# A change to a kernel

A Trainium2 kernel in Tile. Each change is traced through the code before it is run; then its result is given, and at the end why.

## The inputs

From the reference program:

~~~python
D_MODEL = 1024
BATCH = 1
SEQ = 128
DEPTH = 2
DEC_BATCH = 1
DEC_SEQ = 512
PAST_LEN = 128
GRID_W = 64
W_A = D_MODEL // 2
N_POOL_GROUPS = 4
POOL_GROUP = W_A // N_POOL_GROUPS
POOL_HALF = (1, 2, 4, 8)
N_HEADS_B = 8
HEAD_DIM_B = (D_MODEL // 2) // N_HEADS_B
W_B = N_HEADS_B * HEAD_DIM_B
WIN_H = 8
WIN_W = 16
W_C = D_MODEL // 2
W_D = D_MODEL // 2
CONV_C = 3
CONV_D = 31
N_EVEN = (DEPTH + 1) // 2
N_ODD = DEPTH // 2
IN_EVEN = 2 * W_A + 4 * W_B
IN_ODD = 4 * W_C + 3 * W_D
EPS = 1e-6
kernel_name = "hybrid_pool_natten_conv_dit_step"
_drawn_inputs = setup_inputs
def setup_inputs(seed: int = 0) -> dict:
    key = jax.random.key(seed)
    ks = jax.random.split(key, 24)
    nrm = lambda k, s: jax.random.normal(k, s, jnp.float32)
    D = D_MODEL
    return {
        "x_prompt": nrm(ks[0], (BATCH, SEQ, D)),
        "x_sample": nrm(ks[1], (DEC_BATCH, DEC_SEQ, D)),
        "cache_k": nrm(ks[2], (DEC_BATCH, N_EVEN, N_HEADS_B, PAST_LEN, HEAD_DIM_B)),
        "cache_v": nrm(ks[3], (DEC_BATCH, N_EVEN, N_HEADS_B, PAST_LEN, HEAD_DIM_B)),
        "c": nrm(ks[4], (DEC_BATCH, D)),
        "c_ctx": nrm(ks[5], (D,)),
        "norm_g": 1.0 + 0.02 * nrm(ks[6], (DEPTH, D)),
        "w_mod": 0.5 * D ** -0.5 * nrm(ks[7], (DEPTH, D, 3 * D)),
        "b_mod": 0.02 * nrm(ks[8], (DEPTH, 3 * D)),
        "w_in_even": D ** -0.5 * nrm(ks[9], (N_EVEN, D, IN_EVEN)),
        "w_pool": POOL_GROUP ** -0.5 * nrm(ks[10], (N_EVEN, N_POOL_GROUPS, POOL_GROUP, POOL_GROUP)),
        "pool_scale": 1.0 + 0.1 * nrm(ks[11], (N_EVEN, W_A)),
        "rpb": 0.1 * nrm(ks[12], (N_EVEN, N_HEADS_B, 2 * WIN_H - 1, 2 * WIN_W - 1)),
        "w_out_even": (W_A + W_B) ** -0.5 * nrm(ks[13], (N_EVEN, W_A + W_B, D)),
        "w_in_odd": D ** -0.5 * nrm(ks[14], (N_ODD, D, IN_ODD)),
        "conv_c": CONV_C ** -0.5 * nrm(ks[15], (N_ODD, CONV_C, W_C)),
        "conv_d": CONV_D ** -0.5 * nrm(ks[16], (N_ODD, CONV_D, W_D)),
        "conv_d_b": 0.02 * nrm(ks[17], (N_ODD, W_D)),
        "ln_g": 1.0 + 0.02 * nrm(ks[18], (N_ODD, W_D)),
        "ln_b": 0.02 * nrm(ks[19], (N_ODD, W_D)),
        "w_out_odd": (W_C + W_D) ** -0.5 * nrm(ks[20], (N_ODD, W_C + W_D, D)),
        "final_g": 1.0 + 0.02 * nrm(ks[21], (D,)),
    }
def setup_inputs(seed=0):
    import zlib
    import numpy as np
    out = dict(_drawn_inputs(seed))
    spreads = {}
    factors = {'cache_k': 6.021,
     'cache_v': 5.076,
     'norm_g': 2.86,
     'pool_scale': 3.759,
     'rpb': 64.0,
     'conv_d_b': 26.039,
     'ln_g': 64.0,
     'ln_b': 64.0,
     'final_g': 7.36}
    for name, (base, spread) in spreads.items():
        noise = np.random.default_rng([zlib.crc32(name.encode()), seed]).standard_normal(out[name].shape)
        drawn = base * np.exp(spread * noise) if base else spread * noise
        out[name] = __import__('jax').numpy.asarray(drawn.astype(out[name].dtype))
    for name, factor in factors.items():
        out[name] = (out[name] * factor).astype(out[name].dtype)
    return out
~~~

## The kernel

This version passes the check below. Parts that the changes do not touch are left out, as marked.

~~~python
from contextlib import ExitStack
from functools import partial
import numpy as np
import concourse.bacc as bacc
import concourse.bass as bass
import concourse.tile as tile
from concourse import mybir
from concourse.bass_utils import run_bass_kernel_spmd
from concourse.masks import make_identity
F32 = mybir.dt.float32
F32R = mybir.dt.float32r
BF16 = mybir.dt.bfloat16
AF = mybir.ActivationFunctionType
ALU = mybir.AluOpType
ET = mybir.EngineType
AX = mybir.AxisListType
P = 128
D = 1024
NK = 8
TP = 128
TS = 512
T = TP + TS
H0 = 384
# ... lines 24 to 31 stand in the diff
HD = 64
EPS = 1e-6
# ... lines 34 to 39 stand in the diff
SMALL = [
    ("norm_g", 2 * NK), ("b_mod", 2 * 3 * NK), ("pool_scale", 4), ("conv_c", 4 * 3),
    ("conv_d", 4 * 31), ("conv_d_b", 4), ("ln_g", 4), ("ln_b", 4), ("final_g", NK), ("mask_i", 32), ("mask_e", 2),
]
OFF = {}
_o = 0
for _n, _s in SMALL:
    OFF[_n] = (_o, _o + _s)
    _o += _s
NSMALL = _o
def build(nc, tc, ctx, a):
    V, S, G, PE = nc.vector, nc.scalar, nc.gpsimd, nc.tensor
    PS = bass.MemoryType.PSUM
    const = ctx.enter_context(tc.tile_pool(name="const", bufs=1))
    hpool = ctx.enter_context(tc.tile_pool(name="hpool", bufs=1))
    opool = ctx.enter_context(tc.tile_pool(name="opool", bufs=16))
    wpool = ctx.enter_context(tc.tile_pool(name="wpool", bufs=4))
    cond = const.tile([P, 2 * NK], F32, name="cond")
    small = const.tile([P, NSMALL], F32, name="small")
    def sm(name):
        lo, hi = OFF[name]
        return small[:, lo:hi]
    def view(t, off, dims):
        return bass.AP(tensor=t.tensor, offset=t.offset + off, ap=[list(t.ap[0])] + [list(d) for d in dims])
    def two(t, n):
        return t.rearrange("p (a b) -> p a b", b=n)
    conds = const.tile([P, NK, 32], F32, name="conds")
    G.memset(conds, 0.0)
    eps = const.tile([P, 1], F32, name="eps")
    G.memset(eps, EPS)
    eps2 = const.tile([P, 1], F32, name="eps2")
    ones = const.tile([P, P], F32, name="ones")
    G.memset(ones, 1.0 / D)
    warm = ones.bitcast(BF16)
    sel = const.tile([P, 4, P], F32, name="sel")
    G.memset(sel, 0.0)
    for g in range(4):
        G.memset(sel[32 * g:32 * g + 1, g, :], 1.0)
# ... lines 78 to 80 left out
    G.tensor_tensor(view(fold, 0, [[2, 2], [1, 2]]), view(ident, 0, [[32, 2], [1, 2]]), view(ident, 64, [[32, 2], [1, 2]]),
                    op=ALU.add)
    mod = [const.tile([P, 3, NK, 2], F32, name=f"mod{l}") for l in range(2)]
# ... lines 84 to 86 left out
    def behind(op, prev):
        tc.add_manual_dep(op.ins, prev.ins.name,
                          mybir.DependencyInfo(mybir.DependencyClass.NoSync, mybir.DependencyReason.DATA), reason="order")
    pins = []
    roots = []
    def split(hi, lo, src):
        op = S.copy(hi, src)
        for prev in pins:
            behind(op, prev)
        V.tensor_tensor(lo, src, hi.bitcast(F32), op=ALU.subtract)
    def dma_w(src, eng=S):
        raw = wpool.tile([P, D], F32, name="w_raw", bufs=2)
        eng.dma_start(raw, src)
        return raw
    def split_w(raw):
        hi = wpool.tile([P, D], F32R, name="w_hi")
        lo = wpool.tile([P, D], F32R, name="w_lo")
        split(hi, lo, raw)
        return hi, lo
    order = [a["w_in_even"][m] for m in (4, 0, 5, 1, 6, 2, 7, 3)]
    order += [a["w_v"][:, k * D:(k + 1) * D] for k in range(4)]
    order += [a["w_in_even"][m + i] for i in range(4) for m in (8, 12)] + [a["w_in_even"][23]]
    order += [a["w_out_even"][m] for m in range(NK)]
    order += [a["w_in_odd"][m] for m in (20, 16, 21, 17, 22, 18, 23, 19)]
# ... lines 111 to 120 stand in the diff
        live.append(ready.pop(0))
        if more:
            ahead()
        return live[-1]
    def ahead_behind(op):
        pins.append(op)
        ahead()
        pins.clear()
    def mm_k(ps, w, x_hi, x_lo, k, first, last, hs_=(0, 1)):
        hi, lo = w
        ks = slice(k * P, (k + 1) * P)
        trips = ((hi, x_hi), (hi, x_lo), (lo, x_hi))
        for i, (ww, xx) in enumerate(trips):
            for hf in hs_:
                t0, t1 = HALVES[hf]
                PE.matmul(ps[:, PB + t0:PB + t1], ww[:, ks], xx[k][:, t0:t1],
                          start=(first and i == 0), stop=(last and i == 2))
    def mtile(pool, x_hi, x_lo, more=True):
        w = next_w(len(live), more)
        ps = pool.tile([P, 1024], F32, name="mm")
# ... lines 141 to 143 left out
    def full(ps):
        return ps[:, PB:PB + T]
    def ps_sample(ps):
        return view(ps, PB, [[384, 2], [1, 256]])
    def ps_prompt(ps):
        return ps[:, PB + 256:PB + 384]
    def tok_sample(t):
        return view(t, 0, [[384, 2], [1, 256]])
    SEGS = ((0, slice(256, 384)), (1, None))
    def seg_view(t, seg):
        return tok_sample(t) if seg is None else t[:, seg]
    def stat_add(stat, acc, n, on, first, last):
        w = n // 4
        for g in range(4):
            PE.matmul(stat[32 * g:32 * g + 32, 0:w], on[:, 0:32], acc[:, g * w:(g + 1) * w], start=first, stop=last,
                      tile_position=(0, 32 * g))
    def rsqrt_bcast(stat, rs, bc, n, scale=1.0):
        w = n // 4
        roots.append(S.activation(rs[:, 0:w], stat[:, 0:w], AF.Sqrt, bias=eps, scale=scale))
        op = V.reciprocal(rs[:, 0:w], rs[:, 0:w])
        for g in range(4):
            PE.matmul(bc(g, w), sel[:, g, :], rs[:, 0:w], start=True, stop=True)
        return op
    bm = [sm("b_mod").rearrange("p (l j k) -> p l j k", l=2, j=3)[:, l] for l in range(2)]
    ng = [sm("norm_g").rearrange("p (l k) -> p l k", l=2)[:, l] for l in range(2)]
    def mod_scale(l, k0, n):
        V.scalar_tensor_tensor(hs[l][:, k0:k0 + n, :], mod[l][:, 1, k0:k0 + n, :], 1.0,
                               ng[l][:, k0:k0 + n].unsqueeze(2).broadcast_to([P, n, 2]), op0=ALU.add, op1=ALU.mult)
    def make_h(l, k, xr, tmp):
        h = tmp.tile([P, T], F32, name="h32")
        for c, seg in SEGS:
            S.activation(seg_view(h, seg), seg_view(xr, seg), AF.Identity, bias=mod[l][:, 0, k, c:c + 1],
                         scale=hs[l][:, k, c:c + 1])
        S.copy(h_hi[k], h)
        return h
    w_in = a["w_in_even"]
    gb = [None] * 4
    ga = [None] * 4
    def silu_gb(ps, name):
        t = opool.tile([P, T], F32, name=name, tag="o")
        S.activation(t, full(ps), AF.Silu)
        return t
    def natural(t, mh):
        return view(t, 32 * mh, [[8, 4], [GW, 8], [1, 8]])
    def grouped(ps, mh):
        return view(ps, PB + 384 * mh, [[64, 4], [8, 8], [1, 8]])
    def silu_ga(ps, name):
        t = opool.tile([P, T], F32, name=name, tag="o")
        for mh in range(2):
            S.activation(natural(t, mh), grouped(ps, mh), AF.Silu)
        S.activation(t[:, TS:T], ps_prompt(ps), AF.Silu)
        return t
    modc = ExitStack()
    modp = modc.enter_context(tc.tile_pool(name="modp", bufs=2, side="right"))
# ... lines 198 to 203 stand in the diff
        if len(wts) < len(todo):
            wt = modp.tile([P, D], F32, name="wt")
            nc.sync.dma_start(wt, a["w_modT"][todo[len(wts)]])
            wts.append(wt)
    def fill_mod(n):
        for _ in range(min(n, len(todo))):
            dma_wt()
# ... lines 211 to 218 stand in the diff
                if j == 1:
                    mod_scale(l, 0, NK)
    pmm = ctx.enter_context(tc.tile_pool(name="pmm", bufs=2, space=PS))
    with ExitStack() as st:
        sp = st.enter_context(tc.tile_pool(name="start", bufs=1))
        tmp = st.enter_context(tc.tile_pool(name="starttmp", bufs=2))
        pp = st.enter_context(tc.tile_pool(name="startps", bufs=1, space=PS))
        st.enter_context(tc.manual_schedule(engines={ET.PE, ET.Activation, ET.DVE, ET.SP}))
        wm_f = a["w_mod"]
        def load_mod(d, n=2):
            for j in range(n):
                t = tmp.tile([P, NK, P], F32, name="wm", bufs=11)
                nc.sync.dma_start(t.rearrange("p k n -> p (k n)"), wm_f[len(wms) % 2, d])
                wms.append(t)
# ... lines 233 to 241 left out
        raws.append(dma_w(w_in[21], nc.sync))
# ... lines 243 to 246 left out
        def keep_warm(n):
            for _ in range(n):
                PE.matmul(bc[:, 0:256], warm[:, 0:P], warm, start=True, stop=True)
        S.activation(conds[:, :, 0:2], two(cond, 2), AF.Silu)
        S.activation(eps2, conds[:, 0, 2:3], AF.Sqrt, bias=eps)
# ... lines 252 to 260 left out
        bc2 = two(bc, 512)[:, :, 0:320]
        S.activation(rs, mtr[:, 0:160], AF.Sqrt, bias=eps)
        V.reciprocal(rs, rs)
        keep_warm(6)
        def mod_rows(d):
            acc = macc()
            for k in range(NK):
                for j in range(2):
                    g = 2 * (k % 2) + j
                    PE.matmul(acc[32 * g:32 * g + 32, 0:P], conds[:, k, :], wms[2 * d + j][:, k, :],
# ... lines 271 to 274 left out
        def mod_fin(d, rows):
            PE.matmul(mtr[:, 384:388], rows, fold, start=True, stop=True)
            V.tensor_tensor(mod[0][:, 0:2, d, :], two(mtr[:, 384:388], 2),
                            bm[0][:, 0:2, d].unsqueeze(2).broadcast_to([P, 2, 2]), op=ALU.add)
            mod_scale(0, d, 1)
        def xr(k):
            V.tensor_tensor(two(xk[k], 320), two(xk[k], 320), bc2 if k < 2 else two(r0, 320), op=ALU.mult)
# ... lines 282 to 284 left out
        def lo(k):
            V.tensor_tensor(h_lo[k], h32[k], h_hi[k].bitcast(F32), op=ALU.subtract)
        def warm_up(n):
            for _ in range(n):
                PE.matmul(mtr[:, 160:288], warm[:, 0:P], warm[:, 0:P], start=True, stop=True)
        rows = mod_rows(0)
        for g in range(4):
            PE.matmul(bc[:, (g // 2) * 512 + (g % 2) * 160:(g // 2) * 512 + (g % 2 + 1) * 160], sel[:, g, :], rs,
# ... lines 293 to 295 left out
        first = [split_w(raws[0])]
        load_mod(2, 1)
        raws.append(dma_w(w_in[22], nc.sync))
# ... lines 299 to 301 left out
        fps = [pmm.tile([P, 1024], F32, name="mm") for _ in range(2)]
# ... lines 303 to 313 left out
        first.append(split_w(raws[1]))
# ... lines 315 to 319 left out
        S.copy(two(r0, 320), bc2)
        fps.append(pp.tile([P, 1024], F32, name="mm"))
# ... lines 322 to 325 left out
        first.append(split_w(raws[2]))
# ... lines 327 to 331 left out
        cb = a["condb"]
        nc.sync.dma_start(condb, bass.AP(tensor=cb.tensor, offset=cb.offset, ap=[[0, P], [1, 2 * D]]))
        dma_wt()
        raws.append(dma_w(order.pop(0), nc.sync))
# ... lines 336 to 342 left out
        for k in range(2, NK):
# ... lines 344 to 347 left out
            if k == NK - 2:
                ready.append(split_w(raws[3]))
# ... lines 350 to 353 left out
            if k == 4:
                S.activation(condb, condb, AF.Silu)
# ... lines 356 to 358 left out
        for i in range(3):
            gb[i] = silu_gb(fps[i], f"gb{i}")
    attc = ExitStack()
    att = attc.enter_context(tc.tile_pool(name="att", bufs=2))
    ctxv = att.tile([P, 512], F32, name="ctxv", bufs=1)
    vt = att.tile([P, 5, 512], F32, name="vt", bufs=1)
    NB = 2
    bias = [att.tile([P, 1280], F32, name=f"bias{j}", bufs=1) for j in range(NB)]
    mps = ExitStack()
    ps_s = mps.enter_context(tc.tile_pool(name="ps_s", bufs=2, space=PS))
    ps_t = mps.enter_context(tc.tile_pool(name="ps_t", bufs=1, space=PS))
    ps_o = mps.enter_context(tc.tile_pool(name="ps_o", bufs=1, space=PS))
    mixc = ExitStack()
    mix = mixc.enter_context(tc.tile_pool(name="mix", bufs=2))
    rf = a["rpb"]
    for j in range(NB):
# ... lines 375 to 407 stand in the diff
    nc.sync.dma_start(wp, a["w_pool"])
    def pool_mixer(g):
        half = (1, 2, 4, 8)[g]
        u = mix.tile([P, UW], F32, name="u", bufs=1)
        inv = mix.tile([P, T], F32, name="inv", bufs=1)
        iv = a["inv"][g]
        nc.sync.dma_start(inv, bass.AP(tensor=iv.tensor, offset=iv.offset, ap=[[0, P], [1, T]]))
        for z in (slice(0, U0), slice(U0 + TS, U1), slice(U1 + TP, UW)):
            G.memset(u[:, z], 0.0)
        ps = mtile(pmm, h_hi, h_lo, False)
        for mh in range(2):
            S.copy(natural(u[:, U0:U0 + TS], mh), grouped(ps, mh))
        op = S.copy(u[:, U1:U1 + TP], ps_prompt(ps))
        ahead_behind(op)
        cur, w = u, 1
        while w < 2 * half:
            nx = mix.tile([P, UW], F32, name="ub", bufs=2)
            V.tensor_tensor(nx[:, 0:UW - 2 * w + 1], cur[:, 0:UW - 2 * w + 1], cur[:, w:UW - w + 1], op=ALU.add)
            cur, w = nx, 2 * w
        p = mix.tile([P, T], F32, name="pp")
        for j, (c, seg) in enumerate(SEGS):
            o, n = ((U1, TP), (U0, TS))[j]
            pv, ivv = seg_view(p, seg), seg_view(inv, seg)
            wsum, uu = cur[:, o - half:o - half + n], u[:, o:o + n]
            if seg is None:
                wsum, uu = two(wsum, 256), two(uu, 256)
            V.tensor_tensor(pv, wsum, ivv, op=ALU.mult)
            V.tensor_tensor(pv, pv, uu, op=ALU.subtract)
        return p
    def pool_out(g, p):
        ps = pmm.tile([P, 1024], F32, name="mm")
        for t0, t1 in HALVES:
            PE.matmul(ps[:, PB + t0:PB + t1], wp[:, g, :], p[:, t0:t1], start=True, stop=True)
        ao = mix.tile([P, T], F32, name="ao", bufs=1)
        sc = sm("pool_scale")[:, g:g + 1]
        V.scalar_tensor_tensor(tok_sample(ao), ps_sample(ps), sc, two(ga[g][:, 0:TS], 256), op0=ALU.mult, op1=ALU.mult)
        V.scalar_tensor_tensor(ao[:, 256:384], ps_prompt(ps), sc, ga[g][:, TS:T], op0=ALU.mult, op1=ALU.mult)
        hi = opool.tile([P, T], F32R, name="o_hi", tag="o")
        lo = opool.tile([P, T], F32R, name="o_lo", tag="o")
        split(hi, lo, ao)
        o_hi[g], o_lo[g] = hi, lo
    o_hi = [None] * NK
    o_lo = [None] * NK
    fill_mod(FILL_P[0])
    pend = None
    for g in range(4):
        ga[g] = silu_ga(mtile(pmm, h_hi, h_lo), f"ga{g}")
        fill_mod(FILL_P[1 + 2 * g])
        p = pool_mixer(g)
# ... lines 457 to 462 stand in the diff
    vps.append(pmm.tile([P, 1024], F32, name="mm")[:, 0:512])
    vsl = [slice(0, 128), slice(128, 256), slice(384, 512), slice(512, 640), slice(256, 384)]
    for k2 in range(4):
        fill_mod(FILL_V[k2])
        hi, lo = next_w(len(live))
        for k in (2 * k2, 2 * k2 + 1):
            whi, wlo = (t[:, (k % 2) * 512:(k % 2) * 512 + 512] for t in (hi, lo))
            for c in range(5):
                for n, (xx, ww) in enumerate(((h_hi, whi), (h_hi, wlo), (h_lo, whi))):
                    PE.matmul(vps[c], xx[k][:, vsl[c]], ww, start=(k == 0 and n == 0), stop=(k == NK - 1 and n == 2))
        if k2 == 1:
            pool_out(*pend)
    for c in range(5):
        S.copy(vt[:, c, :], vps[c])
    nc.sync.dma_start(a["out_v"], vt[:, 4, :])
    nc.sync.dma_start(ctxv, a["cache_v"])
# ... lines 479 to 537 stand in the diff
        sume = atp.tile([P, 2], F32, name="sume2")
        sn = atp.tile([P, 256], F32, name="snp", bufs=1)
        s2 = two(sn, P)
        spp = [ps_s.tile([P, 512], F32, name="ps_s") for _ in range(2)]
        for hh in range(2):
            PE.matmul(spp[hh][:, 0:P], c["q32"][HR[hh]], c["k32"][HR[hh]], start=True, stop=True)
            V.tensor_reduce(mx[:, hh:hh + 1], spp[hh][:, 0:P], axis=AX.X, op=ALU.max)
        V.tensor_scalar(mx, mx, -1.0, None, op0=ALU.mult)
        for hh in range(2):
            S.activation(s2[:, hh, :], spp[hh][:, 0:P], AF.Exp, bias=mx[:, hh:hh + 1], scale=1.0,
                         accum_out=sume[:, hh:hh + 1])
        rc = atp.tile([P, 2], F32, name="rc2")
        V.reciprocal(rc, sume)
        V.tensor_tensor(s2, s2, rc.unsqueeze(2).broadcast_to([P, 2, P]), op=ALU.mult)
        c["snp"] = sn
    def flip(pool, sn, n, name="pt"):
# ... lines 554 to 560 stand in the diff
        c = st_[i]
        if b == 0:
            c["po"] = ps_o.tile([P, 512], F32, name="ps_o")
        keys = ((0, 1, -1), (1, -1, 2), (-1, 2, 3), (0, -1, 3))[b]
        for n, k in enumerate(keys):
            for hh in range(2):
                h = 2 * i + hh
                vv = (ctxv if k < 0 else vt[:, k, :])[:, h * HD:(h + 1) * HD]
                PE.matmul(c["po"][HR[hh], b * P:(b + 1) * P], vv, c["pts"][b][hh][:, n * P:(n + 1) * P],
                          start=(n == 0), stop=(n == 2))
    def values_prompt(i):
        c = st_[i]
        pop = ps_s.tile([P, 512], F32, name="ps_s")
        for hh in range(2):
            h = 2 * i + hh
            PE.matmul(pop[HR[hh], 0:P], vt[:, 4, h * HD:(h + 1) * HD], c["ptp"][:, hh * P:(hh + 1) * P], start=True,
                      stop=True)
        popc = atp.tile([P, P], F32, name="popc", bufs=1)
        S.copy(popc, pop[:, 0:P])
        c["popc"] = popc
    def gate_b(i):
        c = st_[i]
        po = c["po"]
        bo = atp.tile([P, T], F32, name="bo", bufs=1)
        V.tensor_tensor(bo[:, 256:384], c["popc"], gb[i][:, 256:384], op=ALU.mult)
        for rh in range(2):
            r0_ = 32 * rh
            for m0 in (1, 4):
                V.tensor_tensor(view(bo, 384 * rh + 8 * m0, [[8, 3], [GW, 4], [1, 8]]),
                                view(po, 64 * (m0 - 1) + r0_, [[64, 3], [8, 4], [1, 8]]),
                                view(gb[i], 64 * m0 + (128 if m0 > 3 else 0) + r0_, [[64, 3], [8, 4], [1, 8]]), op=ALU.mult)
            V.tensor_tensor(view(bo, 384 * rh, [[56, 2], [GW, 4], [1, 8]]),
                            view(po, 384 + r0_, [[64, 2], [8, 4], [1, 8]]),
                            view(gb[i], r0_, [[576, 2], [8, 4], [1, 8]]), op=ALU.mult)
        hi = opool.tile([P, T], F32R, name="o_hi", tag="o")
        lo = opool.tile([P, T], F32R, name="o_lo", tag="o")
        split(hi, lo, bo)
        o_hi[4 + i], o_lo[4 + i] = hi, lo
# ... lines 599 to 623 stand in the diff
            if k < NK - 1:
                yield
        gb3_in(ps)
        yield
# ... lines 628 to 687 stand in the diff
    lp = ctx.enter_context(tc.tile_pool(name="lp", bufs=2))
    pl3 = ctx.enter_context(tc.tile_pool(name="pl3", bufs=1, space=PS))
    pst = ctx.enter_context(tc.tile_pool(name="pst", bufs=1, space=PS))
    class Rot:
        n = 1
        def tile(self, *args, **kw):
            self.n += 1
            return (pl3 if self.n % 3 == 2 else pmm).tile(*args, **kw)
    pl = Rot()
    x2 = [lp.tile([P, T], F32, name=f"x2_{k}", bufs=1) for k in range(NK)]
    def reload_x(m):
# ... lines 699 to 702 left out
    def finish(l, m, ps, res, hs_):
        g = mod[l][:, 2, m, :]
        out = x2[m]
        if len(hs_) == 2:
            segs = ((0, ps_prompt(ps), out[:, 256:384], res[:, 256:384]),
                    (1, ps_sample(ps), tok_sample(out), tok_sample(res)))
        elif hs_[0] == 0:
            segs = tuple((c, ps[:, PB + a0:PB + a1], out[:, a0:a1], res[:, a0:a1]) for c, a0, a1 in ((0, 256, 384), (1, 0, 256)))
        else:
            segs = ((1, ps[:, PB + H0:PB + T], out[:, H0:T], res[:, H0:T]),)
        for c, p_, o_, r_ in segs:
            V.scalar_tensor_tensor(o_, p_, g[:, c:c + 1], r_, op0=ALU.mult, op1=ALU.add)
# ... lines 715 to 719 left out
        if m == NK - 1:
            return sq, V.tensor_tensor(sq, out[:, t0:t1], out[:, t0:t1], op=ALU.mult)
        S.activation(sq, out[:, t0:t1], AF.Square)
        V.tensor_tensor(accs[:, t0:t1], accs[:, t0:t1], sq, op=ALU.add)
# ... lines 724 to 728 left out
        return bc[:, 0:t1 - t0], op
    NG = 3
    def out_proj(l, res_of, emit):
        if not early:
            live.clear()
            ws = [next_w() for _ in range(3)]
            early.extend(pl.tile([P, 1024], F32, name="mm") for _ in ws)
            for ks in (range(4), range(4, NK)):
                for w, ps in zip(ws, early):
                    for k in ks:
                        mm_k(ps, w, o_hi, o_lo, k, k == 0, k == NK - 1)
# ... lines 740 to 746 stand in the diff
        res = [res_of(m) for m in ms]
        pss = [pl.tile([P, 1024], F32, name="mm") for _ in ms]
        later = []
        for hf, (t0, t1) in enumerate(HALVES):
            for n, m in enumerate(ms):
                if m == NK - 1:
                    for step in later[:-2]:
                        step()
                    later = later[-2:]
                for k in range(NK):
                    mm_k(pss[n], ws[n], o_hi, o_lo, k, k == 0, k == NK - 1, (hf,))
# ... lines 758 to 761 left out
            if l == 1 and hf == 1:
                spare = pl.tile([P, 1024], F32, name="mm")
                for _ in range(18):
                    PE.matmul(spare[:, 0:128], warm[:, 0:P], warm[:, 0:P], start=True, stop=True)
# ... lines 766 to 769 left out
            if later:
                with tc.issue_after(op.ins):
                    later.pop(0)()
            bc, op = norm_half(hf, stat, sq, bc)
            if later:
                with tc.issue_after(op.ins):
                    for step in later:
                        step()
            if l == 1 and hf == 0:
                later = emit(0, bc)
            else:
                for step in emit(hf, bc):
                    step()
    def emit_h(hf, bc):
        t0, t1 = HALVES[hf]
        def step(k):
            xr = lp.tile([P, H0], F32, name="xr2")
            segs = ((1, 0, 256), (0, 256, 384)) if hf == 0 else ((1, H0, T),)
            for c, a0, a1 in segs:
                b0, b1 = a0 - t0, a1 - t0
                V.scalar_tensor_tensor(xr[:, b0:b1], x2[k][:, a0:a1], hs[1][:, k, c:c + 1], bc[:, b0:b1],
                                       op0=ALU.mult, op1=ALU.mult)
            for c, a0, a1 in segs:
                S.activation(h_hi[k][:, a0:a1], xr[:, a0 - t0:a1 - t0], AF.Identity, bias=mod[1][:, 0, k, c:c + 1])
            for c, a0, a1 in segs:
                V.scalar_tensor_tensor(h_lo[k][:, a0:a1], xr[:, a0 - t0:a1 - t0], mod[1][:, 0, k, c:c + 1],
                                       h_hi[k][:, a0:a1].bitcast(F32), op0=ALU.add, op1=ALU.subtract)
        return [partial(step, k) for k in range(NK)]
# ... lines 798 to 800 left out
    fill_mod(99)
    modc.close()
    lq = ctx.enter_context(tc.tile_pool(name="lq", bufs=2))
    gl = [lq.tile([P, GWD], F32, name=f"gl{i}", bufs=1) for i in range(4)]
    G1 = PADC + TS + PADC
    for i in range(4):
        for z in (slice(0, PADC), slice(PADC + TS, G1), slice(G1 + TP, GWD)):
            G.memset(gl[i][:, z], 0.0)
    def glu(i, psb, psa):
        sg = lq.tile([P, T], F32, name="sg", tag="tmp")
        sig = S.activation(sg, full(psb), AF.Sigmoid)
        V.tensor_tensor(two(gl[i][:, PADC:PADC + TS], 256), ps_sample(psa), tok_sample(sg), op=ALU.mult)
        V.tensor_tensor(gl[i][:, G1:G1 + TP], ps_prompt(psa), sg[:, 256:384], op=ALU.mult)
        return sig
    lead = (20, 16, 21)
    live.clear()
    ws = [next_w() for _ in lead]
    lps = [pl.tile([P, 1024], F32, name="mm") for _ in lead]
# ... lines 819 to 823 left out
    pins.append(glu(0, lps[0], lps[1]))
    ps = mtile(pl, h_hi, h_lo)
    pins.clear()
# ... lines 827 to 830 left out
    cc = sm("conv_c").rearrange("p (i w) -> p i w", w=3)
# ... lines 832 to 838 left out
    CW = 1 + TS + 1 + TP + 1
    for i in range(4):
        psc = mtile(pl, h_hi, h_lo)
        cs = lq.tile([P, T], F32, name="cs", tag="tmp")
        S.copy(cs, full(psc))
        pc = lq.tile([P, CW], F32, name="pc", bufs=1)
        for z in (0, TS + 1, CW - 1):
            G.memset(pc[:, z:z + 1], 0.0)
        psx = mtile(pl, h_hi, h_lo)
        V.tensor_tensor(two(pc[:, 1:1 + TS], 256), ps_sample(psx), tok_sample(cs), op=ALU.mult)
        V.tensor_tensor(pc[:, 2 + TS:2 + T], ps_prompt(psx), cs[:, 256:384], op=ALU.mult)
        c3 = lq.tile([P, CW - 2], F32, name="c3", bufs=1)
        S.activation(c3, pc[:, 0:CW - 2], AF.Copy, scale=cc[:, i, 0:1])
        for w in (1, 2):
            V.scalar_tensor_tensor(c3, pc[:, w:w + CW - 2], cc[:, i, w:w + 1], c3, op0=ALU.mult, op1=ALU.add)
        psg = mtile(pl, h_hi, h_lo)
        sgc = lq.tile([P, T], F32, name="sgc", tag="tmp")
        S.activation(sgc, full(psg), AF.Silu)
        psb = mtile(pl, h_hi, h_lo)
        co = lq.tile([P, T], F32, name="co", tag="tmp")
        V.tensor_tensor(co, full(psb), sgc, op=ALU.mult)
        V.tensor_tensor(tok_sample(co), tok_sample(co), two(c3[:, 0:TS], 256), op=ALU.mult)
        V.tensor_tensor(co[:, 256:384], co[:, 256:384], c3[:, TS + 1:T + 1], op=ALU.mult)
        put_o(i, co)
    def gate_d(i):
        psg = mtile(pl, h_hi, h_lo)
        gd[i] = opool.tile([P, T], F32, name="gd", tag="o")
        S.activation(gd[i], full(psg), AF.Silu)
    for i in range(3):
        gate_d(i)
    cd = sm("conv_d").rearrange("p (i w) -> p i w", w=31)
    cv = []
    for i in range(4):
        z = lp.tile([P, TG], F32, name="cv", tag=f"cv{i}", bufs=1)
        V.tensor_scalar(z, gl[i][:, 0:TG], cd[:, i, 0:1], sm("conv_d_b")[:, i:i + 1], op0=ALU.mult, op1=ALU.add)
        for w in range(1, 31):
            V.scalar_tensor_tensor(z, gl[i][:, w:w + TG], cd[:, i, w:w + 1], z, op0=ALU.mult, op1=ALU.add)
        cv.append(z)
    GH = ((0, TG // 2), (TG // 2, TG))
    def total(name, parts):
        acc = lq.tile([P, TG], F32, name="lnacc", bufs=1)
        V.tensor_tensor(acc, parts[0], parts[1], op=ALU.add)
        V.tensor_tensor(acc, acc, parts[2], op=ALU.add)
        V.tensor_tensor(acc, acc, parts[3], op=ALU.add)
# ... lines 883 to 885 left out
    for t0, t1 in GH:
        ps = pst.tile([P, 512], F32, name="bc")
        PE.matmul(ps[:, 0:t1 - t0], ones, mu[:, t0:t1], start=True, stop=True)
        for i in range(4):
            V.scalar_tensor_tensor(cv[i][:, t0:t1], ps[:, 0:t1 - t0], -2.0, cv[i][:, t0:t1], op0=ALU.mult, op1=ALU.add)
# ... lines 891 to 893 left out
    for t0, t1 in GH:
# ... lines 895 to 899 left out
        for i in range(4):
            V.tensor_tensor(cv[i][:, t0:t1], cv[i][:, t0:t1], bc[:, 0:t1 - t0], op=ALU.mult)
    for i in range(4):
        zd = lq.tile([P, TG], F32, name="zd", tag="tmp")
        S.activation(zd, cv[i], AF.Silu, bias=sm("ln_b")[:, i:i + 1], scale=sm("ln_g")[:, i:i + 1])
        do = lq.tile([P, T], F32, name="do", tag="tmp")
        V.tensor_tensor(tok_sample(do), two(zd[:, 0:TS], 256), tok_sample(gd[i]), op=ALU.mult)
        V.tensor_tensor(do[:, 256:384], zd[:, TS + PADC:TS + PADC + TP], gd[i][:, 256:384], op=ALU.mult)
        put_o(4 + i, do)
    def emit_y(hf, bc):
        t0, t1 = HALVES[hf]
        n = t1 - t0
        if hf == 0:
            ys = [lq.tile([P, 2, H0], F32, name="y", bufs=4) for _ in range(4)]
        else:
            ys = [two(lq.tile([P, GWD], F32, name="y1", tag=f"gl{i}", bufs=1)[:, 0:2 * n], n) for i in range(4)]
        def step(m):
            y = ys[m // 2]
            V.scalar_tensor_tensor(y[:, m % 2, 0:n], x2[m][:, t0:t1], sm("final_g")[:, m:m + 1], bc,
                                   op0=ALU.mult, op1=ALU.mult)
# ... lines 920 to 923 left out
        return [partial(step, m) for m in range(NK)]
# ... lines 925 to 930 left out
def kernel(x_prompt, x_sample, cache_k, cache_v, c, c_ctx, norm_g, w_mod, b_mod, w_in_even, w_pool, pool_scale,
           rpb, w_out_even, w_in_odd, conv_c, conv_d, conv_d_b, ln_g, ln_b, w_out_odd, final_g):
    A = {k: np.asarray(v) for k, v in locals().items()}
# ... lines 934 to 949 left out
    arr["condb"] = np.ascontiguousarray(np.stack([A["c_ctx"], A["c"].reshape(-1)]))
# ... lines 951 to 954 left out
    flip = A["rpb"][0][:, ::-1, ::-1].reshape(NH, RB)
    z = np.zeros((NH, 32), f)
    arr["rpb"] = np.ascontiguousarray(np.concatenate([z, flip, np.zeros((NH, RBW - 32 - RB), f)], axis=1))
    arr["w_pool"] = np.ascontiguousarray(A["w_pool"][0].transpose(1, 0, 2))
    inv = np.zeros((4, T), f)
    for g, half in enumerate((1, 2, 4, 8)):
        cnt = []
        for t in (TS, TP):
            pos = np.arange(t)
            cnt.append(1.0 / (np.clip(pos + half, 0, t) - np.clip(pos - half, 0, t)))
# ... lines 965 to 968 left out
    mask_i = np.where((j >= cl) & (j < cl + 16), 0.0, NEG).astype(f)
    mask_e = np.where(np.arange(P)[:, None] // 64 == np.arange(2)[None, :], 0.0, NEG).astype(f)
    small = {
# ... lines 972 to 976 left out
        "ln_b": vec(A["ln_b"].reshape(-1)), "final_g": vec(A["final_g"]), "mask_i": mask_i, "mask_e": mask_e,
    }
    arr["small"] = np.ascontiguousarray(np.concatenate([small[n] for n, _ in SMALL], axis=1))
# ... lines 980 to 984 left out
    for n, s in (("y", (P, NK, T)), ("k", (4, P, TP)), ("v", (P, 512))):
# ... lines 986 to 992 left out
    k = r["out_k"].reshape(NH, HD, TP).transpose(0, 2, 1)
    v = r["out_v"].reshape(TP, NH, HD).transpose(1, 0, 2)
    return (yp[None], ys[None], np.ascontiguousarray(k)[None, None], np.ascontiguousarray(v)[None, None])
~~~

## The check

Each version is built for the chip and then run in the instruction-level simulator with its race detector on. The run must end, and the outputs must be finite and agree with the reference within bounds. A version can fail by a data race, a semaphore race, a deadlock, NaN or inf, wrong values, a read of memory that it has not written, or a refusal by the build. The simulator fills memory that was never written with NaN and refuses most reads of bytes that still belong to an earlier tile. Tile gives a tile its slot at its first write; tiles of one tag take their slots in the order in which the code first writes them, while other ready work may be reordered; a deadlock over slots is found when the kernel is built.

## Change 1, to the kernel above

~~~diff
--- before.py
+++ after.py
@@ -24,8 +24,7 @@
 PB = 128
 HALVES = ((0, H0), (H0, T))
 AHEAD = 2
-FILL = ((1, 1, 2), (2, 0, 1), (1, 1, 1), (1, 2, 2))
-FILL_P, FILL_V, FILL_O = (2, 1, 1, 1, 1, 1, 0, 1, 0), (2, 2, 2, 2), (2, 2, 2, 2, 2, 2, 2)
+FILL_P, FILL_V, FILL_O = (2, 1, 1, 1, 1, 1, 0, 1, 0), (2, 2, 2, 2), (1, 1, 1)
 GW = 64
 ROWS = 8
 NH = 8
@@ -34,6 +33,8 @@
 NEG = -1e30
 RB = 15 * 31
 RBW = 576
+STEPS = ((1, 2, 1), (1, 2, 1), (1, 2, 1), (1, 2, 1)) + ((1, 2, 1), (1, 2, 1), (1, 2, 1), (1, 1, 1)) * 2
+STEPS += ((1, 1, 1), (1, 1, 0), (1, 1, 0), (1, 1, 1))
 PADC = 15
 TG = TP + PADC + TS + 1
 UPAD = 8
@@ -111,10 +112,13 @@
     order += [a["w_in_odd"][m + i] for i in range(4) for m in (4, 8, 12, 0)]
     order += [a["w_in_odd"][m] for m in range(24, 28)]
     order += [a["w_out_odd"][m] for m in range(NK)]
-    ready, live = [], []
+    ready, live, pre = [], [], []
+    def prefetch():
+        while order and len(pre) < 2:
+            pre.append(dma_w(order.pop(0), nc.sync))
     def ahead():
-        while order and len(live) + len(ready) < 4 and len(ready) < AHEAD:
-            ready.append(split_w(dma_w(order.pop(0))))
+        while (order or pre) and len(live) + len(ready) < 4 and len(ready) < AHEAD:
+            ready.append(split_w(pre.pop(0) if pre else dma_w(order.pop(0))))
     def next_w(free=0, more=True):
         del live[:free]
         ahead()
@@ -198,6 +202,7 @@
     condb = modp.tile([P, 2, D], F32, name="condb", bufs=1)
     junk = modp.tile([P, D], BF16, name="junk", bufs=1)
     wts = []
+    by_hand = []
     todo = [(0, 2, d) for d in range(NK)] + [(1, j, d) for j in (1, 0, 2) for d in range(NK)]
     done = {}
     def dma_wt():
@@ -211,8 +216,10 @@
             l, j, d = todo.pop(0)
             wt = wts.pop(0)
             for c in range(2):
-                tc.keep_in_program_order(V.scalar_tensor_tensor(
-                    junk, wt, 1.0, condb[:, c, :], op0=ALU.mult, op1=ALU.mult, accum_out=mod[l][:, j, d, c:c + 1]))
+                op = V.scalar_tensor_tensor(junk, wt, 1.0, condb[:, c, :], op0=ALU.mult, op1=ALU.mult,
+                                            accum_out=mod[l][:, j, d, c:c + 1])
+                if not by_hand:
+                    tc.keep_in_program_order(op)
             if d == NK - 1:
                 m = mod[l][:, j]
                 V.tensor_tensor(m, m, bm[l][:, j].unsqueeze(2).broadcast_to([P, NK, 2]), op=ALU.add)
@@ -375,33 +382,28 @@
         G.memset(bias[j][:, 0:128], 0.0)
         G.memset(bias[j][:, 384:512], 0.0)
         G.memset(view(bias[j], 640, [[384, 2], [1, 128]]), 0.0)
-    def load_raw(half):
-        t = att.tile([P, 4, 256], F32, name="raw_b", bufs=1)
+    raw_b = []
+    def load_raw(i):
+        t = att.tile([P, 2, 256], F32, name="raw_b", bufs=1)
         for r in range(8):
             for m in range(2):
                 p0 = 64 * m + 8 * r
                 nc.sync.dma_start(t[p0:p0 + 8], bass.AP(
-                    tensor=rf.tensor, offset=rf.offset + 4 * half * RBW + 31 * r + 8 * m + 24,
-                    ap=[[1, 8], [RBW, 4], [1, 256]]))
-        return t
-    raws_b = [load_raw(0)]
-    def raw_of(i, j):
-        return raws_b[-1][:, 2 * (i % 2) + j, :]
+                    tensor=rf.tensor, offset=rf.offset + 2 * i * RBW + 31 * r + 8 * m + 24,
+                    ap=[[1, 8], [RBW, 2], [1, 256]]))
+        raw_b[:] = [t]
     bs = [[t[:, 128:512], t[:, 512:896], t[:, 0:384], t[:, 896:1280]] for t in bias]
-    def bias_inner(i):
-        if i == 2:
-            raws_b.append(load_raw(1))
-        for j, t in enumerate(bias):
-            ab = t[:, 128:384]
-            G.tensor_tensor(view(ab, 0, [[64, 4], [8, 8], [1, 8]]), view(raw_of(i, j), 248, [[-8, 4], [-31, 8], [-1, 8]]),
-                            view(sm("mask_i"), 0, [[8, 4], [0, 8], [1, 8]]), op=ALU.add)
-            G.tensor_copy(view(t, 512, [[256, 2], [1, 128]]), two(ab, 128))
-    def bias_edge(i):
-        for j, t in enumerate(bias):
-            for s in range(2):
-                G.tensor_scalar(view(t, 896 + 256 * s, [[64, 2], [8, 8], [1, 8]]),
-                                view(raw_of(i, j), 240, [[-8, 2], [-31, 8], [-1, 8]]), sm("mask_e")[:, s:s + 1], None,
-                                op0=ALU.add)
+    def bias_inner(j):
+        t = bias[j]
+        ab = t[:, 128:384]
+        G.tensor_tensor(view(ab, 0, [[64, 4], [8, 8], [1, 8]]), view(raw_b[0][:, j, :], 248, [[-8, 4], [-31, 8], [-1, 8]]),
+                        view(sm("mask_i"), 0, [[8, 4], [0, 8], [1, 8]]), op=ALU.add)
+        G.tensor_copy(view(t, 512, [[256, 2], [1, 128]]), two(ab, 128))
+    def bias_edge(j):
+        for s in range(2):
+            G.tensor_scalar(view(bias[j], 896 + 256 * s, [[64, 2], [8, 8], [1, 8]]),
+                            view(raw_b[0][:, j, :], 240, [[-8, 2], [-31, 8], [-1, 8]]), sm("mask_e")[:, s:s + 1], None,
+                            op0=ALU.add)
     UW = UPAD + TS + UPAD + TP + UPAD
     U0, U1 = UPAD, UPAD + TS + UPAD
     wp = mix.tile([P, 4, P], F32, name="wp", bufs=1)
@@ -457,6 +459,8 @@
         if pend:
             pool_out(*pend)
         pend = (g, p)
+        if g == 1:
+            load_raw(0)
         fill_mod(FILL_P[2 + 2 * g])
     vps = [ps_s.tile([P, 512], F32, name="ps_s") for _ in range(2)]
     vps += [ps_t.tile([P, 512], F32, name="ps_t"), ps_o.tile([P, 512], F32, name="ps_o")]
@@ -479,59 +483,70 @@
     mixc.close()
     atc = ExitStack()
     atp = atc.enter_context(tc.tile_pool(name="atp", bufs=2))
-    def k_in(i, ps):
-        kh = atp.tile([P, 2, T], F32R, name="kh", bufs=1)
-        kl = atp.tile([P, 2, T], F32R, name="kl", bufs=1)
-        k32 = atp.tile([P, TP], F32, name="k32", bufs=1)
+    HR = (slice(0, 64), slice(64, 128))
+    st_ = [{} for _ in range(4)]
+    kl = atp.tile([P, 2, T], F32R, name="kl", bufs=1)
+    for hh in range(2):
+        G.memset(kl[HR[1 - hh], hh, :].bitcast(F32), 0.0)
+    def ctx_in(i):
         cs = atp.tile([P, 2, P], F32, name="ctxk", bufs=1)
         nc.sync.dma_start(cs, a["cache_k"][:, i])
-        S.copy(kh[:, :, 256:384], cs)
-        V.tensor_tensor(kl[:, :, 256:384], cs, kh[:, :, 256:384].bitcast(F32), op=ALU.subtract)
+        st_[i]["cs"] = cs
+    def k_in(i, ps):
+        kh = atp.tile([P, 2, T], F32R, name="kh")
+        k32 = atp.tile([P, TP], F32, name="k32", bufs=1)
         for hh in range(2):
             hr, ot = HR[hh], HR[1 - hh]
             S.copy(tok_sample(kh[hr, hh, :]), ps_sample(ps[hr]))
             nc.sync.dma_start(tok_sample(kh[ot, hh, :]).bitcast(F32), tok_sample(kh[hr, hh, :]).bitcast(F32))
+        S.copy(kh[:, :, 256:384], st_[i]["cs"])
+        S.copy(k32, ps_prompt(ps))
+        nc.sync.dma_start(a["out_k"][i], k32)
+        st_[i].update(kh=kh, kps=ps, k32=k32)
+    def k_lo(i):
+        kh, ps, cs = (st_[i][n] for n in ("kh", "kps", "cs"))
+        for hh in range(2):
+            hr = HR[hh]
             V.tensor_tensor(tok_sample(kl[hr, hh, :]), ps_sample(ps[hr]), tok_sample(kh[hr, hh, :]).bitcast(F32),
                             op=ALU.subtract)
-            nc.sync.dma_start(tok_sample(kl[ot, hh, :]).bitcast(F32), tok_sample(kl[hr, hh, :]).bitcast(F32))
-        S.copy(k32, ps_prompt(ps))
-        nc.sync.dma_start(a["out_k"][i], k32)
-        st_[i].update(kh=kh, kl=kl, k32=k32)
+        for hh in range(2):
+            hr = HR[hh]
+            V.tensor_tensor(kl[hr, hh, 256:384], cs[hr, hh], kh[hr, hh, 256:384].bitcast(F32), op=ALU.subtract)
     def q_in(i, ps):
         qq = atp.tile([P, 2, TS], F32R, name="qq")
         q32 = atp.tile([P, TP], F32, name="q32", bufs=1)
-        for hh in range(2):
-            hr, ot = HR[hh], HR[1 - hh]
-            for o, off, step, n in ((0, 64, 320, 192), (384, 0, 576, 64)):
-                src = view(ps[hr], PB + off, [[step, 2], [1, n]])
-                qs = slice(o, o + 2 * n)
-                S.activation(two(qq[hr, hh, qs], n), src, AF.Copy, scale=0.125)
-                V.scalar_tensor_tensor(two(qq[ot, hh, qs], n), src, 0.125, two(qq[hr, hh, qs].bitcast(F32), n),
-                                       op0=ALU.mult, op1=ALU.subtract)
+        pieces = [(hh, slice(o, o + 2 * n), view(ps[HR[hh]], PB + off, [[step, 2], [1, n]]), n)
+                  for hh in range(2) for o, off, step, n in ((0, 64, 320, 192), (384, 0, 576, 64))]
+        for hh, qs, src, n in pieces:
+            S.activation(two(qq[HR[hh], hh, qs], n), src, AF.Copy, scale=0.125)
         S.activation(q32, ps_prompt(ps), AF.Copy, scale=0.125)
+        for hh, qs, src, n in pieces:
+            V.scalar_tensor_tensor(two(qq[HR[1 - hh], hh, qs], n), src, 0.125, two(qq[HR[hh], hh, qs].bitcast(F32), n),
+                                   op0=ALU.mult, op1=ALU.subtract)
         st_[i].update(qq=qq, q32=q32, pts={}, sns={})
-    HR = (slice(0, 64), slice(64, 128))
-    st_ = [{} for _ in range(4)]
-    def softmax(i, b, hh, sps):
-        sn = atp.tile([P, 384], F32, name="sn", bufs=4)
-        mx = atp.tile([P, 1], F32, name="mx")
-        V.tensor_tensor_reduce(out=sn, in0=sps[:, 0:384], in1=bs[hh][b], scale=-1.0, scalar=3e38,
-                               op0=ALU.add, op1=ALU.min, accum_out=mx)
-        sume = atp.tile([P, 1], F32, name="sume")
-        S.activation(sn, sn, AF.Exp, bias=mx, scale=-1.0, accum_out=sume)
-        rc = atp.tile([P, 1], F32, name="rc")
-        V.reciprocal(rc, sume)
-        V.tensor_scalar(sn, sn, rc, None, op0=ALU.mult)
-        return sn
     def scores(i, b):
         c = st_[i]
         sps = [ps_s.tile([P, 512], F32, name="ps_s") for _ in range(2)]
         for hh in range(2):
             qv = c["qq"][:, hh, 128 * b:128 * b + 128]
-            for n, kk in enumerate((c["kh"], c["kl"])):
+            for n, kk in enumerate((c["kh"], kl)):
                 km = kk[:, hh, 128 * b:128 * b + 384] if b < 3 else view(kk[:, hh, :], 0, [[256, 3], [1, 128]])
                 PE.matmul(sps[hh][:, 0:384], qv, km, start=(n == 0), stop=(n == 1))
-        c["sns"][b] = [softmax(i, b, hh, sps[hh]) for hh in range(2)]
+        sns = []
+        for hh in range(2):
+            sn = atp.tile([P, 384], F32, name="sn", bufs=4)
+            mx = atp.tile([P, 1], F32, name="mx", bufs=4)
+            V.tensor_tensor_reduce(out=sn, in0=sps[hh][:, 0:384], in1=bs[hh][b], scale=-1.0, scalar=3e38,
+                                   op0=ALU.add, op1=ALU.min, accum_out=mx)
+            sume = atp.tile([P, 1], F32, name="sume", bufs=4)
+            S.activation(sn, sn, AF.Exp, bias=mx, scale=-1.0, accum_out=sume)
+            sns.append((sn, sume))
+        c["sns"][b] = sns
+    def norm(i, b):
+        for sn, sume in st_[i]["sns"][b]:
+            rc = atp.tile([P, 1], F32, name="rc", bufs=4)
+            V.reciprocal(rc, sume)
+            G.tensor_scalar(sn, sn, rc, None, op0=ALU.mult)
     def prompt_scores(i):
         c = st_[i]
         mx = atp.tile([P, 2], F32, name="mx2")
@@ -554,7 +569,7 @@
         tps = pool.tile([P, 512], F32, name=pool.name)
         for k in range(n):
             PE.transpose(tps[:, k * P:(k + 1) * P], sn[:, k * P:(k + 1) * P], ident)
-        pt = atp.tile([P, n * P], F32, name=name, bufs=3 if n == 3 else 1)
+        pt = atp.tile([P, n * P], F32, name=name, bufs=2 if n == 3 else 1)
         S.copy(pt, tps[:, 0:n * P])
         return pt
     def values(i, b):
@@ -599,25 +614,24 @@
     def gb3_in(ps):
         gb[3] = opool.tile([P, T], F32, name="gb3", tag="o")
         S.copy(gb[3], full(ps))
-        tc.keep_in_program_order(S.activation(gb[3], gb[3], AF.Silu))
+        S.activation(gb[3], gb[3], AF.Silu)
     early = []
-    k_ready = []
     def stream():
         for i in range(4):
             for take in (q_in, k_in):
                 w = next_w(len(live))
+                prefetch()
+                if take is k_in:
+                    ctx_in(i)
                 ps = pmm.tile([P, 1024], F32, name="mm")
                 for k in range(NK):
                     mm_k(ps, w, h_hi, h_lo, k, k == 0, k == NK - 1)
                     if k < NK - 1:
                         yield
-                if take is k_in:
-                    k_ready.append(partial(k_in, i, ps))
-                else:
-                    take(i, ps)
+                take(i, ps)
                 yield
-            fill_mod(sum(FILL[i]))
         w = next_w(len(live))
+        prefetch()
         ps = pmm.tile([P, 1024], F32, name="mm")
         for k in range(NK):
             mm_k(ps, w, h_hi, h_lo, k, k == 0, k == NK - 1)
@@ -628,60 +642,73 @@
         live.clear()
         for n in range(2):
             w = next_w(0)
+            prefetch()
             ps = pmm.tile([P, 1024], F32, name="mm")
             early.append((w, ps))
             for k in range(NK - 1):
                 mm_k(ps, w, o_hi, o_lo, k, k == 0, False)
                 yield
-    with tc.manual_schedule(engines={ET.PE}):
+    prefetch()
+    with tc.manual_schedule(engines={ET.PE, ET.Activation, ET.DVE, ET.Pool, ET.SP}):
+        by_hand.append(1)
         work = stream()
         def feed(n):
             for _ in range(n):
                 if next(work, StopIteration) is StopIteration:
                     return
-        def block(n):
-            if n >= 1 and n <= 16:
-                i1, b1 = divmod(n - 1, 4)
-                c1 = st_[i1]
-                if b1 == 0:
-                    c1["ptp"] = flip(ps_s, c1["snp"], 2, "ptp")
-                p0 = flip(ps_t, c1["sns"][b1][0], 3)
-            if n >= 2:
-                i2, b2 = divmod(n - 2, 4)
-                if b2 == 0:
-                    values_prompt(i2)
-                values(i2, b2)
-                if b2 == 3:
-                    gate_b(i2)
-            if n >= 1 and n <= 16:
-                c1["pts"][b1] = [p0, flip(ps_t, c1["sns"][b1][1], 3)]
+        def flips(n):
+            i, b = divmod(n, 4)
+            c = st_[i]
+            if b == 1:
+                c["ptp"] = flip(ps_s, c["snp"], 2, "ptp")
+            c["pts"][b] = [flip(pool, sn, 3) for pool, (sn, _) in zip((ps_t, ps_s), c["sns"][b])]
+        def outs(n):
+            i, b = divmod(n, 4)
+            if b == 1:
+                values_prompt(i)
+            values(i, b)
+            if b == 3:
+                gate_b(i)
+        for j in range(2):
+            bias_inner(j)
+            bias_edge(j)
         feed(16)
-        bias_inner(0)
-        bias_edge(0)
-        k_ready.pop()()
-        feed(4)
+        load_raw(1)
+        k_lo(0)
+        feed(6)
         for n in range(16):
             i, b = divmod(n, 4)
-            if b == 0:
+            scores(i, b)
+            if b == 3 and i < 3:
+                k_lo(i + 1)
+            if b == 1:
                 prompt_scores(i)
-            scores(i, b)
-            if b == 2 and i < 3:
-                bias_inner(i + 1)
-            if b == 3 and i < 3:
-                bias_edge(i + 1)
-                k_ready.pop()()
-            feed(2)
-            block(n)
-            feed(2 if n < 13 else 1)
+            feed(STEPS[n][0])
+            norm(i, b)
+            if i < 3 and b == 2:
+                bias_inner(0)
+                bias_inner(1)
+            if i < 3 and b == 3:
+                bias_edge(0)
+                bias_edge(1)
+                if i < 2:
+                    load_raw(i + 2)
+            if n:
+                flips(n - 1)
+            fill_mod(1)
+            feed(STEPS[n][1])
+            if n:
+                outs(n - 1)
+            feed(STEPS[n][2])
         feed(1)
-        block(16)
-        feed(1)
-        block(17)
+        flips(15)
+        feed(2)
+        outs(15)
         feed(99)
         for w, ps in early:
             mm_k(ps, w, o_hi, o_lo, NK - 1, False, True)
         early = [ps for _, ps in early]
-        fill_mod(FILL_O[0] + FILL_O[1])
+    by_hand.clear()
     atc.close()
     attc.close()
     mps.close()
@@ -740,7 +767,8 @@
         for m in range(NK - NG):
             ps = early.pop(0) if early else mtile(pl, o_hi, o_lo)
             finish(l, m, ps, res_of(m), (0, 1))
-            fill_mod(FILL_O[2 + m])
+            if l == 0 and m < len(FILL_O):
+                fill_mod(FILL_O[m])
         ms = list(range(NK - NG, NK))
         live.clear()
         ws = [next_w() for _ in ms]
~~~

### Trace

1. The hunks, in diff order.
   - Constants: `FILL` goes, `FILL_O` shrinks, and `STEPS` (16 triples) arrives.
   - `pre`/`prefetch` put up to two `w_raw` DMAs on `nc.sync`; `ahead` takes from `pre` first.
   - `by_hand` drops `keep_in_program_order` inside the hand-ordered region.
   - `raw_b` becomes `[P, 2, 256]` per pair; `bias_inner`/`bias_edge` take j.
   - `load_raw(0)` moves into the pool loop.
   - `ctx_in`, `k_in` and `k_lo` are split; `kl` becomes one tile, zeroed in its off halves; `kh` gets two slots.
   - `q_in` is reordered, with `q32` still `bufs=1`.
   - `scores` leaves out normalisation, and `norm` does it on Pool.
   - `flip` has 2 `pt` slots, and flips alternate between `ps_t` and `ps_s`.
   - `stream` calls `take` directly.
   - The main loop is ordered by hand on PE, Activation, DVE, Pool and SP; `prompt_scores` moves from b == 0 to b == 1.
   - `out_proj` guards its fill.

2. `FILL` counts. `FILL_P` sums to 8, `FILL_V` to 8, and `fill_mod(1)` runs 16 times: 32, equal to `todo` (8 + 24). The later fills find nothing left, so `mod[1]` is complete. This closes.

3. Weight order. Can `pre` upset the order of weights? `prefetch` pops from the front of `order`, and `ahead` drains `pre` before it touches `order`, so the sequence is kept. At most two raws stay unsplit, against `bufs=2`, and a third DMA is issued only after a pop whose split precedes it in the code. This closes.

4. `stream` trips. Each of q and k takes 8 `next` calls: seven yields for k = 0..6, and the eighth runs k = 7 and then `take`. Numbering the calls:
   - q0 1–8, k0 9–16, q1 17–24, k1 25–32, q2 33–40, k2 41–48, q3 49–56, k3 57–64, gb3 65–72, early from 73.
   - `feed(16)` ends with `k_in(0)`, and `feed(6)` reaches 22.
   - n = 0 with (1, 2, 1) runs 23; then 24, 25; then 26. n = 1 runs 27–30, n = 2 runs 31–34, n = 3 runs 35–38.

5. `kl` and `kh`. `k_lo(1)` at n = 3 follows `k_in(1)` (call 32, n = 2) and `scores(0, 3)`. `k_lo(2)` at n = 7 follows call 48 (n = 6), and `k_lo(3)` at n = 11 follows call 64 (n = 10). The off halves of `kl` are zeroed by Pool, and context columns are written only in the own half. `kh(2)` at call 48 reuses `kh(0)`, last read at n = 3. This closes.

6. PSUM `mm` slots (two). k2 (call 41, n = 4) takes k1's slot, released by `k_lo(1)` at n = 3. k3 (call 57, n = 8) follows `k_lo(2)`. Early 0 (call 73, n = 13) follows `k_lo(3)`. These close. `po` is allocated at b == 0 of `outs`, after the previous `gate_b`. That closes too.

7. `k32`, one slot. `k_in(1)` writes it at call 32 in n = 2; `prompt_scores(0)` reads `k32(0)` at n = 1, earlier. In order.

8. `q32`, one slot: `q32 = atp.tile([P, TP], F32, name="q32", bufs=1)`. The writer is `S.activation(q32, ps_prompt(ps), AF.Copy, scale=0.125)`; the only reader is `PE.matmul(spp[hh][:, 0:P], c["q32"][HR[hh]], ...)` in `prompt_scores`. By step 4 `q_in(1)` runs at call 24, in the middle feed of n = 0. `prompt_scores(0)` runs at n = 1. The second tile's first write therefore stands in the code before the first tile's read. Activation must stop at this write until PE has executed `prompt_scores(0)`.

9. That alone is not a cycle, as PE may run ahead of Activation. Can PE reach that matmul? PE's instructions after call 24 are k1's matmuls (25, 26), `scores(0, 1)`, then the `spp` matmuls.
   - k1's weights were split two stages back, and its `mm` slot was released by `k_lo(0)`.
   - `scores(0, 1)` needs the two `ps_s` slots, which DVE's `tensor_tensor_reduce` of `scores(0, 0)` releases earlier.
   - `spp` needs both `ps_s` slots again: `ps_s` has `bufs=2`, and they hold `scores(0, 1)` until DVE's `tensor_tensor_reduce` of n = 1 has read them.

10. Can DVE reach that reduction while Activation is stopped? DVE's order from call 24 begins with the four `scalar_tensor_tensor` of `q_in(1)`. They need the `qq` activations, which precede the `q32` one.
    - Call 25 starts k1: `next_w(len(live))` clears `live` and pops `ready`, leaving live 1 and ready 1. `more` is true, so `ahead()` calls `split_w(pre.pop(0))`.
    - `split` issues `op = S.copy(hi, src)` on Activation, behind the stopped `q32` write, then `V.tensor_tensor(lo, src, hi.bitcast(F32), op=ALU.subtract)` on DVE, which reads `hi`.
    - Activation and DVE are both in the set given to `manual_schedule`, so neither may step over its head instruction. DVE cannot pass `lo`, ahead of the reductions of `scores(0, 1)`.

11. The ring: Activation's `q32(1)` write waits for PE's read of `q32(0)`. PE's `spp` matmul waits for the `ps_s` slots that DVE's reduction of n = 1 would free. DVE cannot pass `lo`, which waits for Activation's `S.copy`, which is behind the `q32` write. Before the change `prompt_scores` ran at b == 0, ahead of the feeds, and only PE was ordered by hand. The same pattern recurs with `q_in(2)` at call 40 (n = 4) against `prompt_scores(1)` at n = 5.

12. Remaining places, briefly.
    - `norm` on Pool reads SBUF only, so the Trainium skill's rule that GpSimd cannot reach PSUM is respected.
    - `sn` with 4 slots: `scores(n)` needs the pair of n − 2, whose flips come at n − 1. In order.
    - `pt` with 2 slots per size is consumed by `outs` before the next `flips`. In order.
    - `raw_b`, one slot: `load_raw(1)` follows both edges of pair 0, and later loads follow the edges too.
    - Tag `o`: at `gate_b(3)` the seventeenth tile, `lo`, takes gb3's slot after `bo` has read it.

13. Weighing: the ring of steps 8–11 needs no particular timing, only the written order on three engines and the slot counts. Nothing else found is a fault. The forecast is a slot deadlock, met while the kernel is built.

Verdict before the run: it deadlocks (chance of passing: 4 in 100).

### Result

The version deadlocked.

~~~text
DeadlockException: Deadlock detected!
Tile q32_1841 (needed by I-1846, InstActivation from kernel.py::522) is waiting for a slot of tag 'q32' (without tag= or offset=, a tile's tag is its name) of pool 'atp' (bufs=1); all of that tag's slots are held by q32_1662.
Tile ps_s_1891 (needed by I-1893, InstMatmult from kernel.py::558) is waiting for a slot of tag 'ps_s' (without tag= or offset=, a tile's tag is its name) of pool 'ps_s' (bufs=2); all of that tag's slots are held by ps_s_1872, ps_s_1873.
Tile w_raw_1855 (needed by I-1856, InstDMACopy from kernel.py::100) is waiting for a slot of tag 'w_raw' (without tag= or offset=, a tile's tag is its name) of pool 'wpool' (bufs=2); all of that tag's slots are held by w_raw_1676, w_raw_1763.
If the tiles on a line above must be live at the same time, raise bufs= for their tag or give some of them another tag.
  line 1015, in kernel: with tile.TileContext(nc) as tc, ExitStack() as ctx:
~~~

## Why change 1 failed

Another version passed the same check. Against the failing version:

~~~diff
--- before.py
+++ after.py
@@ -514,7 +514,7 @@
             V.tensor_tensor(kl[hr, hh, 256:384], cs[hr, hh], kh[hr, hh, 256:384].bitcast(F32), op=ALU.subtract)
     def q_in(i, ps):
         qq = atp.tile([P, 2, TS], F32R, name="qq")
-        q32 = atp.tile([P, TP], F32, name="q32", bufs=1)
+        q32 = atp.tile([P, TP], F32, name="q32")
         pieces = [(hh, slice(o, o + 2 * n), view(ps[HR[hh]], PB + off, [[step, 2], [1, n]]), n)
                   for hh in range(2) for o, off, step, n in ((0, 64, 320, 192), (384, 0, 576, 64))]
         for hh, qs, src, n in pieces:
~~~

`q32` has one slot: `q32 = atp.tile([P, TP], F32, name="q32", bufs=1)`. `feed(16)` and `feed(6)` end at call 22 of the stream. In n = 0 the feeds run calls 23 to 26, and call 24 runs `q_in(1)`, which writes the second `q32`. The first one's only reader, `prompt_scores(0)`, now stands under `if b == 1:`, in n = 1. Activation therefore stops at I-1846, waiting for `q32_1662`.

PE reaches that reader's matmul, I-1893, but needs a `ps_s` slot; `ps_s_1872` and `ps_s_1873`, likely the pair of `scores(0, 1)`, hold both. The DVE reductions that would free them stand behind call 25's `V.tensor_tensor(lo, src, hi.bitcast(F32), op=ALU.subtract)`. That reads what `S.copy(hi, src)` writes, and the copy is queued behind the stopped activation. The `w_raw` line is likely a consequence: the unsplit raws keep both slots.

The deciding rule comes from the code and the message: a hand-ordered engine may not pass an instruction that waits for a slot. In the passing kernel `prompt_scores` ran at b == 0, before the feeds, and only PE was hand-ordered.

The repair drops `bufs=1`, so the pool's `bufs=2` applies. It is a cure: call 40 (n = 4) reuses `q32(0)`, read at n = 1, and call 56 (n = 8) reuses `q32(1)`, read at n = 5.

On a chip. The build stops while the instructions are being ordered, so no program exists and nothing reaches a chip.

The trace in hindsight. The forecast was right. Steps 8 to 11 decided it, and the message confirms two links: `q32` held by its earlier tile, and the `spp` matmul short of a `ps_s` slot. The call counts recount correctly: 24 in n = 0, 40 in n = 4, 48 in n = 6, 57 in n = 8.

Step 12 is false in "`pt` with 2 slots per size": `bufs=2 if n == 3 else 1` gives `ptp` one slot. Its order still holds, since `values_prompt` reads `ptp` in the same iteration that writes it.

Step 3 holds in code order, but its raws become the third line of the message once Activation stops. The later pass of the version with the `q32` change settles the doubts on `k32`, `kl`, `sn` and the `mm` slots in the simulator.

To carry over. When a change hand-orders more engines and moves a reader later, check for each one-slot tag that the next tile's first write stands after the old tile's last read in the code. If it does not, follow each engine's queue from that write for a ring through slots such as `ps_s`.
